# A change to a kernel

A Trainium2 kernel in raw Bass. Each change is traced through the code before it is run; then its result is given, and at the end why.

## The inputs

From the reference program:

~~~python
D_MODEL = 1024
BATCH = 1
SEQ = 256
DEPTH = 2
N_MEM = 256
EPS = 1e-6
A_WIDTH = 512
CONV_WIDTH = 3
POOL_WINDOWS = (2, 4, 8, 16)
POOL_GROUP = 128
B_WIDTH = 512
C_HEADS = 8
C_LATENT = 128
C_HEAD_DIM = 64
IDX_HEADS = 8
IDX_DIM = 64
DSA_TOPK_MAX = 256
Q_BLOCK = 128
REL_BUCKETS = 32
REL_MAX_DIST = 128
D_HEADS = 4
D_KEY = 128
D_VAL = 128
CHUNK = 64
X_HEADS = 4
X_HEAD_DIM = 256
N_KEYS = 128
N_EXPERTS = 16384
PEER_HEADS = 8
PEER_QDIM = 256
PEER_HALF = 128
PEER_TOPK = 16
PEER_BLOCK = 128
EVEN_SPLITS = (512, 512, 512, 512)
ODD_SPLITS = (1024, 128, 512, 64, 8, 512, 512, 512, 512)
EVEN_IN = 2048
ODD_IN = 3784
MIX_WIDTH = 1024
BLOCK = 128
MLA_HEADS = 8
MLA_Q_LORA = 256
MLA_KV_LORA = 128
MLA_NOPE = 64
MLA_ROPE = 32
MLA_V = 64
ROPE_BASE = 10000.0
DIL_HEADS = 8
DIL_HEAD_DIM = 64
DIL_PATTERNS = ((128, 1), (512, 4), (2048, 16))
SWA_Q_HEADS = 16
SWA_KV_HEADS = 2
SWA_HEAD_DIM = 64
SWA_WINDOW = 128
D_FF = -(-8 * D_MODEL // (3 * 256)) * 256
N_ODD = DEPTH // 2
def setup_inputs(seed=0):
    out = dict(first_inputs(seed))
    for name, value in second_inputs(seed + 1).items():
        if name != "x":
            out[name + "_2"] = value
    return out
def setup_inputs(seed=0):
    import zlib
    import numpy as np
    out = dict(_drawn_inputs(seed))
    spreads = {}
    factors = {'even_pool_scale': 2.901,
     'odd_kv_norm': 8.0,
     'odd_hg_norm': 6.684,
     'mem_norm': 5.988,
     'xattn_norm': 7.456,
     'peer_norm': 4.487,
     'e_q_norm_2': 7.498,
     'e_kv_norm_2': 4.002,
     'ffn_norm_2': 2.745,
     'o_sinks_2': 3.558}
    for name, (base, spread) in spreads.items():
        noise = np.random.default_rng([zlib.crc32(name.encode()), seed]).standard_normal(out[name].shape)
        drawn = base * np.exp(spread * noise) if base else spread * noise
        out[name] = __import__('jax').numpy.asarray(drawn.astype(out[name].dtype))
    for name, factor in factors.items():
        out[name] = (out[name] * factor).astype(out[name].dtype)
    return out
~~~

## The kernel

This version passes the check below. Parts that the changes do not touch are left out, as marked.

~~~python
from contextlib import ExitStack
import concourse.bass as bass
from concourse import mybir
import numpy as np
P = 128
T = 256
NT = T // P
D = 1024
DC = D // P
EPS = 1e-6
BLK = 1024
SLOTS = 2
NBUF = 4
BANKS = 4
ALL_BANKS = 8
# ... lines 16 to 19 left out
N_KEYS = 128
# ... lines 21 to 26 left out
F32 = mybir.dt.float32
F32R = mybir.dt.float32r
U32 = mybir.dt.uint32
ALU = mybir.AluOpType
ACT = mybir.ActivationFunctionType
AX = mybir.AxisListType
VECS = [("mix_norm", 16), ("xattn_norm", 16), ("peer_norm", 16), ("mem_norm", 8), ("final_norm", 8),
        ("attn_norm_2", 16), ("ffn_norm_2", 16), ("final_norm_2", 8), ("even_conv_w", 12),
        ("even_pool_scale", 4), ("odd_kv_norm", 1), ("odd_hg_norm", 4), ("hgrn_gamma", 8),
        ("e_q_norm_2", 2), ("e_kv_norm_2", 1)]
VOFF, _n = {}, 0
for _name, _w in VECS:
    VOFF[_name] = _n
    _n += _w
NVEC = _n
CST = {"ident": 0, "ones": 128, "iota": 256}
NCST = 384
NORMS = [("mix0", DC, "mix_norm", 0), ("mem", DC, "mem_norm", 0), ("x0", DC, "xattn_norm", 0),
         ("peer0", DC, "peer_norm", 0), ("mix1", DC, "mix_norm", 8), ("x1", DC, "xattn_norm", 8),
         ("peer1", DC, "peer_norm", 8), ("mix2", DC, "attn_norm_2", 0), ("final", DC, "final_norm", 0),
         ("ffn0", DC, "ffn_norm_2", 0), ("mix3", DC, "attn_norm_2", 8), ("ffn1", DC, "ffn_norm_2", 8),
         ("final2", DC, "final_norm_2", 0)]
NORM_NO = {n[0]: i for i, n in enumerate(NORMS)}
GATHERED = [n[0] for n in NORMS if n[0] != "x0"]
GATHERS = DC - 2
ADDS = {"mix0": "even_out", "x0": "x0o", "peer0": None, "mix1": "odd_out", "x1": "x1o", "peer1": None,
        "mix2": "e_out", "ffn0": "ffn0d", "mix3": "o_out", "ffn1": "ffn1d"}
def attention_items(kind):
    heads = {"x0": 4, "x1": 4, "dsa": 8, "mla": 16, "swa": 16}[kind]
    return [(h, tt) for h in range(heads) for tt in range(NT)]
ATT_LAG_PT, ATT_LAG_O = 3, 6
ATT_LAG_OT = ATT_LAG_O + 2
DEEP = 4
# ... lines 60 to 66 stand in the diff
PEER_RAW = 4
RAW = {"mix0": [("even_in", m) for m in range(16)], "peer0": [("peer0q", m) for m in range(PEER_RAW)], "peer1": [("peer1q", m) for m in range(PEER_RAW)],
       "mix1": [("odd_in", m) for m in (CKV, *HF, *HQ[0:2])], "x1": [("x1q", m) for m in range(8)],
       "mix2": [("mla_in", m) for m in range(13)], "mix3": [("swa_in", m) for m in range(9)],
       "ffn0": [("ffn0gu", m, s) for m in range(FC) for s in range(2)],
       "ffn1": [("ffn1gu", m, s) for m in range(FC) for s in range(2)]}
RAW_KEYS = {key for keys in RAW.values() for key in keys}
REWRITTEN = ["peer0", "mix1", "peer1"]
def plan_groups():
    groups, blocks = [], []
    def g(key, reader):
        groups.append((key, "dve" if key in RAW_KEYS else reader))
    def lin(name, n, reader, per=1):
        for m in range(n):
            g((name, m), reader)
            for b in range(per):
                blocks.append(((name, m, b), (name, m)))
    def att(kind, reader):
        items = attention_items(kind)
        for i in range(len(items) + ATT_LAG_O):
            if i < len(items):
                g((kind, "S", i), reader)
            if 0 <= i - ATT_LAG_PT < len(items):
                g((kind, "PT", i - ATT_LAG_PT), "act")
            if 0 <= i - ATT_LAG_O < len(items):
                g((kind, "O", i - ATT_LAG_O), "dve")
            if i - ATT_LAG_OT == len(items) // 2 - 1:
                for tt in range(NT):
                    g((kind, "OT", tt, 0), "both")
        for tt in range(NT):
            g((kind, "OT", tt, 1), "both")
    def norm(name):
        g(("norm", name), "act")
# ... lines 100 to 166 left out
    def scores(tt):
        for h in range(8):
            g(("is", tt, h), "act")
# ... lines 170 to 263 left out
def build_stacks(nc, x, mem, vecs, cst, w_stream, iw_w, sinks, rel_bias, c_cnt, c_neg, c_masks, c_bucket,
# ... lines 265 to 267 left out
    BNO = {key: n for n, (key, _) in enumerate(blocks)}
# ... lines 269 to 275 left out
    bank_of, before, holder, turn = [], [], {}, 0
    for n, (key, _) in enumerate(groups):
        turned = ("peer0turned", "peer1turned")
        turn = BANKS + key[1] if key[0] in ("peer0slotT", "peer1slotT") else key[1] if key[0] in turned else \
# ... lines 280 to 284 left out
    with ExitStack() as ctx:
        def sb(name, shape, dt=F32):
            return ctx.enter_context(nc.sbuf_tensor(name, shape, dt))
        def sem(name):
            return ctx.enter_context(nc.semaphore(name))
# ... lines 290 to 350 left out
        _, ml_kB, ml_roots = stage(("ml_before", [MEM0], F32), ("ml_kB", [2, 4, 256], F32), ("ml_roots", [3, 256], F32))
        sw_q, sw_k, sw_v, sw_bias, sw_own = stage(
            ("sw_q", [8, 256], F32), ("sw_k", [2, 256], F32), ("sw_v", [2, 128], F32), ("sw_bias", [32, 256], F32),
            ("sw_own", [2, 128], F32))
        ff_s, ff_f, ff_g, ff_u, ff_aH, ff_aL = stage(
            ("ff_s", [2, 256], F32), ("ff_f", [2, 256], F32), ("ff_g", [2, 256], F32), ("ff_u", [2, 256], F32),
            ("ff_aH", [FC, 256], F32R), ("ff_aL", [FC, 256], F32R))
        sb("arena", [P, 32768])
        (sq,) = stage(("sq", [DC, T], F32))
        (onehot,) = stage(("onehot", [16, P], F32))
        act_in, wgtH, wgtL = stage(("act_in", [4, T], F32), ("wgtH", [2, T], F32R), ("wgtL", [2, T], F32R))
        sb("shared", [P, DC * T])
        hn2 = sb("hn", [P, 2, DC, T], F32R)
        hnH, hnL = hn2[:, 0], hn2[:, 1]
        ring = sb("ring", [P, SLOTS, 2 * BLK])
        wH, wL = sb("wH", [P, NBUF, BLK], F32R), sb("wL", [P, NBUF, BLK], F32R)
        act_out = sb("act_out", [P, 2, T])
        root_sb, mem_root = act_out[:, 0, :], act_out[:, 1, :]
        vec = sb("vec", [P, NVEC])
        con = sb("con", [P, NCST])
        iww = sb("iww", [P, DC, 8])
        snk = sb("snk", [P, 16])
        rb = sb("rb", [32, 8])
        slotT = sb("slotT", [P, 3, T])
        small = sb("small", [P, 96])
        eps = small[:, 80:81]
        lbv = sb("lbv", [P, 24])
        psum = [ctx.enter_context(nc.psum_tensor(f"bank{i}", [P, 512], F32)) for i in range(ALL_BANKS)]
        psacc = psum[BANKS:]
        rel_dram = nc.dram_tensor("rel_table", [8, 512], F32, kind="Internal").ap()
        relb_dram = nc.dram_tensor("relb_rows", [P, 8, 512], F32, kind="Internal").ap()
        h_dram = nc.dram_tensor("h_parked", [2, P, DC, T], F32, kind="Internal").ap()
        act_dram = nc.dram_tensor("act_parked", [N_KEYS, P, T], F32, kind="Internal").ap()
# ... lines 384 to 389 stand in the diff
            return vec[:, VOFF[name] + c:VOFF[name] + c + 1]
        def spread(ap, axis, n):
            u = ap.unsqueeze(axis)
            shape = list(u.shape)
            shape[axis] = n
            return u.broadcast_to(shape)
        group_done = sem("group_done")
        read_by = {"act": sem("read_by_act"), "dve": sem("read_by_dve")}
        bank_high = sem("bank_high")
        slot_in = [sem(f"slot_in{i}") for i in range(SLOTS)]
        w_high, w_low = sem("w_high"), sem("w_low")
        v_done = sem("v_done")
        values, highs = sem("values"), sem("highs")
        sq_done, hn_done, gathered = sem("sq_done"), sem("hn_done"), sem("squares_gathered")
        chain_v, chain_a = sem("chain_v"), sem("chain_a")
        x_in, mem_in, con_in, cst_in, cnt_in, odd_in_s, rb_in, ml_in, sw_in = [
            sem(n) for n in ("x_in", "mem_in", "tables_in", "small_weights_in", "cnt_in", "odd_consts_in", "relb_in", "mla_consts_in",
                             "swa_bias_in")]
        h_parked, h_back_in, kv_back_in = [sem(n) for n in ("h_parked", "h_back_in", "x1_kv_back_in")]
        kv_parked = [sem(f"x1_kv_parked{i}") for i in range(2)]
        zero_done, ev_y, pooled = sem("zero_done"), sem("ev_y"), sem("pooled")
        att_logits, att_probs = sem("att_logits"), sem("att_probs")
        tops, exps, picks = sem("tops"), sem("exps"), sem("picks")
        onehots, weighted, wgt_high, wgt_low = [sem(n) for n in ("onehots", "weighted", "wgt_high", "wgt_low")]
        u_done, u_read, g_done, g_read = [sem(n) for n in ("u_done", "u_read", "g_done", "g_read")]
        u_cross, u_acted = sem("u_cross_part_copied"), sem("u_wide_acted")
        act_parked = [sem(f"act_parked{i}") for i in range(2)]
        act_back = [sem(f"act_back{i}") for i in range(4)]
        act_sums, dve_sums = sem("act_sums"), sem("dve_sums")
        bucket_in, table_out, rows_out = [sem(n) for n in ("bucket_in", "rel_table_out", "relb_rows_out")]
        lb_max, lb_exp = sem("lb_max"), sem("lb_exp")
        hg_sig, hg_ln, hg_diff, hg_exp, hg_prod = [sem(n) for n in ("hg_sig", "hg_ln", "hg_diff", "hg_exp", "hg_prod")]
# ... lines 422 to 445 left out
        def split_high(eng, b, i=0):
# ... lines 447 to 459 left out
            eng.activation(wH[:, b % NBUF, :], raw(b), ACT.Copy).then_inc(w_high, 1)
        pools = [range(BNO[("peer0q", 8, 0)], BNO[("x1k", 4, 0)]),
                 range(BNO[("peer1q", 8, 0)], BNO[("peer1u", 0)] + AHEAD - 9)]
        def split_low(eng, b, i=0):
            if isinstance(i, int) and any(b in (r.start, r.stop) for r in pools):
                eng.wait_ge(w_low, b)
            eng.wait_ge(w_high, i * 4 + (b + 1))
            eng.tensor_tensor(wL[:, b % NBUF, :], raw(b), wH[:, b % NBUF, :].bitcast(F32),
                              ALU.subtract).then_inc(w_low, 1)
# ... lines 469 to 485 left out
        def filled(eng, key, feeding=True):
# ... lines 487 to 489 left out
            return psum[bank_of[NO[key]]]
# ... lines 491 to 516 left out
        def added(eng, name, c=DC - 1):
            if name in ("peer0", "peer1"):
                read_of(eng, (name + "turned", c), eng is not act_engine)
# ... lines 520 to 534 left out
        def _(sp):
# ... lines 536 to 542 left out
            with sp.Fori(1, npairs // SLOTS) as i:
# ... lines 544 to 552 left out
        def _(pool):
# ... lines 554 to 564 left out
            def park(l):
                pool.wait_ge(read_by["dve"], rank[NO[(f"x{l}o", DC - 1)]])
                pool.dma_start(h_dram[l], h).then_inc(h_parked, 16)
                fed[id(pool)] = [pools[l].start, split_low, lambda b: b in pools[l]]
# ... lines 569 to 580 left out
                b0 = BNO[(f"peer{l}u", 0)]
                assert fed[id(pool)][0] == b0 + NBUF
                del fed[id(pool)]
                for b in range(b0 + NBUF, pools[l].stop):
                    split_low(pool, b)
# ... lines 586 to 638 left out
        def _(pe):
            at = [0]
            stands = [0]
            def bank(key):
# ... lines 643 to 646 left out
                return psum[bank_of[n]]
            def reused(n):
                if before[n] is not None:
# ... lines 650 to 665 left out
            def norm(name, parts, ready, base):
                ps = bank(name)
                for c, part in enumerate(parts):
                    pe.wait_ge(ready, base + c + 1)
                    last = pe.matmul(ps[:, 0:T], ones, part, start=(c == 0), stop=(c == len(parts) - 1))
# ... lines 671 to 688 left out
            def lin(name, ms, src, nk=DC, per=1, width=P, first=None, ready=None, norm_of=None, parts=None, open_groups=LEAD):
                ms = list(ms)
                parts = list(parts or range(nk))
                lead = ms[0:open_groups] if first is not None else []
                summed = bank(("norm", norm_of)) if lead and norm_of and norm_of not in ("mix1", "mix2") else None
                held = [bank((name, m)) for m in lead]
                for k in parts if lead else []:
                    if summed is not None and k == 2:
                        sums_of(norm_of, summed)
# ... lines 698 to 732 left out
            def spin(turns):
# ... lines 734 to 736 left out
                for _ in range(turns):
                    pe.matmul(psum[bank_of[n]][:, :], wH[:, b % NBUF, 0:P], wH[:, b % NBUF, 0:512], start=True, stop=True)
# ... lines 739 to 804 left out
            def peer(l):
# ... lines 806 to 826 left out
                n0, b0 = NO[(p + "slotT", 0)], BNO[(p + "u", 0)]
# ... lines 828 to 831 left out
                def acts(i, c):
                    if isinstance(i, int) and 4 * i + c < BANKS:
                        evacuated(c)
                    else:
                        pe.wait_ge(u_read, i * 4 + (l * N_KEYS + c + 1 - BANKS))
                    pe.wait_ge(w_low, i * 4 + (b0 + c + 1))
                    blk = both((wH, wL), FULL, (b0 + c) % NBUF)
                    for k in range(DC):
                        last = product(psum[c % BANKS][:, 0:T], both(blk, FULL, slice(k * P, (k + 1) * P)),
                                       both(hn, FULL, k), k == 0, k == DC - 1)
                    last.then_inc(u_done, 1)
                def wide_acts(i, c):
                    pe.wait_ge(u_read, i * 4 + (l * N_KEYS + c + 1 - BANKS))
                    pe.wait_ge(w_low, i * 4 + (b0 + c + 1))
                    high, low = both((wH, wL), FULL, (b0 + c) % NBUF)
                    bank2 = psum[c % BANKS][:, :].rearrange("p (a b) -> p a b", a=2)
# ... lines 848 to 853 left out
                def tokens(i, j):
                    if not isinstance(i, int):
                        pe.wait_ge(g_read, i * 4 + (l * T // 4 + j + 1 - BANKS))
                    elif j >= NT:
                        evacuated(BANKS + j)
# ... lines 859 to 861 left out
                        last = pe.matmul(psacc[j][:, m * P:(m + 1) * P], onehot[:, k, :], onehot[:, 8 + k, :],
                                         start=True, stop=True)
                    last.then_inc(g_done, 1)
                def outs(i, c):
                    pe.wait_ge(wgt_low, i * 4 + (l * N_KEYS + c + 1))
                    pe.wait_ge(w_low, i * 4 + (b0 + N_KEYS + c + 1))
                    blk = both((wH, wL), FULL, (b0 + N_KEYS + c) % NBUF)
                    for tt in range(NT):
                        for half in range(2):
                            last = product(psacc[2 * tt + half][:, :],
                                           both(wgt, FULL, c % 2, slice(tt * P, (tt + 1) * P)),
                                           both(blk, FULL, slice(half * 512, (half + 1) * 512)),
                                           isinstance(i, int) and (i, c) == (0, 0), False)
                    last.then_inc(v_done, 1)
                for j in range(4):
                    acts(0, j)
                with pe.Fori(1, AHEAD // 4 - 1) as i:
                    for j in range(4):
                        acts(i, j)
                for j in range(2):
                    acts(0, AHEAD - 4 + j)
                for tt in range(NT):
                    ps = bank((p + "slotT", tt))
                    pe.wait_ge(picks, NT * l + tt + 1)
                    for k, src in enumerate((pr_g[tt], pr_i1[tt], pr_i2[tt])):
                        last = pe.transpose(ps[:, k * P:(k + 1) * P], src.rearrange("p a b -> p (a b)"), ident)
                    last.then_inc(group_done, 1)
                for j in range(2):
                    acts(0, AHEAD - 2 + j)
                for j in range(4):
                    wide_acts(0, AHEAD + j)
                    tokens(0, j)
                with pe.Fori(1, T // 16) as i:
# ... lines 895 to 903 stand in the diff
                with pe.Fori(1, N_KEYS // 4) as i:
                    for j in range(4):
                        outs(i, j)
                stands[0] = b0 + 2 * N_KEYS
                for half in range(2):
                    for by in (act_sums, dve_sums):
                        pe.wait_ge(by, 2 * l + half + 1)
                    for c in range(4 * half, 4 * half + 4):
                        ps = bank((p + "turned", c))
                        for tt in range(NT):
                            last = pe.transpose(ps[:, tt * P:(tt + 1) * P], sums[:, tt, c * P:(c + 1) * P], ident)
                        last.then_inc(group_done, 1)
            def ffn(l):
                f = f"ffn{l}"
                pairs = [(m, s) for m in range(FC) for s in range(2)]
                summed = bank(("norm", f))
                held = [bank((f + "gu", m, s)) for m, s in pairs[0:LEAD]]
                for k in range(DC):
                    if k == 2:
                        sums_of(f, summed)
                    for (m, s), ps in zip(pairs, held):
                        blk = w((f + "gu", m, s))
                        if (m, s) == (0, 0):
                            normed(f, k)
                        last = product(ps[:, 0:T], both(blk, FULL, slice(k * P, (k + 1) * P)), both(hn, FULL, k),
                                       k == 0, k == DC - 1)
                        if k == DC - 1:
                            last.then_inc(group_done, 1)
                for m, s in pairs[LEAD:]:
                    ps = bank((f + "gu", m, s))
                    blk = w((f + "gu", m, s))
                    for k in range(DC):
# ... lines 936 to 971 left out
            def scores(tt):
                for hd in range(8):
                    r = slice(64 * (hd % 2), 64 * (hd % 2) + 64)
                    ps = bank(("is", tt, hd))
# ... lines 976 to 992 left out
            for tt in range(NT):
                ps = bank(("iw", tt))
                for k in range(DC):
                    for part in hn:
                        last = pe.matmul(ps[:, 0:8], part[:, k, tt * P:(tt + 1) * P].bitcast(F32), iww[:, k, :],
                                         start=(k == 0 and part is hn[0]), stop=(k == DC - 1 and part is hn[1]))
# ... lines 999 to 1113 left out
        def _(act):
# ... lines 1115 to 1124 left out
            def root(key, n, dst=root_sb, cols=T, bias=eps):
                if key[0] == "norm" and key[1] not in ("mem", "x0"):
# ... lines 1127 to 1129 left out
                    ps = psum[bank_of[NO[key]]]
# ... lines 1131 to 1134 left out
            def high(dst, src, key=None):
# ... lines 1136 to 1140 left out
                act.activation(dst, src, ACT.Copy).then_inc(highs, 1)
            def high_of(key, dst, scale=1.0, src=lambda ps: ps[:, 0:T]):
                ps = filled(act, key)
                act.activation(dst, src(ps), ACT.Copy, scale=scale).then_inc(bank_high, 1)
            def squares(name, then=None):
# ... lines 1146 to 1151 left out
                for c in range(DC):
# ... lines 1153 to 1160 left out
                    if name in RAW:
                        act.activation(raw_rows(name)[0][:, c, :], h[:, c, :], ACT.Copy,
# ... lines 1163 to 1171 left out
                if name in REWRITTEN:
                    for c in range(DC):
                        splits[0] += 1
                        act.wait_ge(values, splits[0])
                        act.activation(hnH[:, c, :], sq[:, c, :], ACT.Copy).then_inc(highs, 1)
# ... lines 1177 to 1190 left out
            def copy(key, dst, rows=P, cols=T, scale=1.0):
                ps = take(key)
                act.activation(dst, ps[0:rows, 0:cols], ACT.Copy, scale=scale).then_inc(read_by["act"], 1)
            def attention(kind):
# ... lines 1195 to 1201 left out
                for i in range(len(items) + ATT_LAG_O):
# ... lines 1203 to 1228 left out
                    if 0 <= j < len(items):
# ... lines 1230 to 1234 left out
                        act.activation(att_PT[:, j % DEEP, 0:span], ps[:, 0:span], ACT.Copy).then_inc(read_by["act"], 1)
# ... lines 1236 to 1255 left out
            def peer(l):
                p = f"peer{l}"
                squares(p)
                for b in range(2):
                    for m in PEER_MS[b]:
                        if m < PEER_RAW:
                            high(pr_q[0][:, m, :], pr_raw[:, m, :], (p + "q", m))
                        else:
                            high_of((p + "q", m), pr_q[0][:, m, :])
                    if b and l == 0:
                        copy(("x1k", 0), x1_k[:, 0, :])
                    for tt in range(NT):
                        for f in range(2):
                            copy((p + "s", tt, b, f),
                                 pr_s[:, tt, 8 * b + 4 * f:8 * b + 4 * f + 4, :].rearrange("p a b -> p (a b)"), cols=512)
                if l == 0:
                    for m in range(1, 8):
                        if m >= 2:
                            act.wait_ge(kv_parked[m % 2], 16 * (m // 2))
                        copy(("x1k", m), x1_k[:, m % 2, :])
                    for hh in range(2):
                        for tt in range(NT):
                            if hh:
                                act.wait_ge(kv_parked[tt], 16 * 5)
                            copy(("x1v", hh, tt), x1_v[:, tt, :], cols=512)
                feed(act, NO[(p + "slotT", 0)])
                b0 = BNO[(p + "u", 0)]
                assert fed[id(act)][0] == b0 + NBUF
                def acted(i, c):
                    act.wait_ge(u_done, i * 4 + (l * N_KEYS + c + 1))
                    if l or not isinstance(i, int) or 4 * i + c >= 2:
                        act.wait_ge(act_parked[c % 2], i * 32 + 16 * (l * N_KEYS // 2 + c // 2))
                    act.activation(act_out[:, c % 2, :], psum[c % BANKS][:, 0:T],
                                   ACT.Gelu_apprx_tanh).then_inc(u_read, 1)
                    split_high(act, b0 + NBUF + c, i)
                    act.wait_ge(u_read, i * 4 + (l * N_KEYS + c + 1))
                    act.dma_start(act_dram[bass.ds(i * 4 + c, 1)].rearrange("a p t -> p a t"),
                                  act_out[:, c % 2, :].unsqueeze(1)).then_inc(act_parked[c % 2], 16)
# ... lines 1294 to 1304 stand in the diff
                def gated(i, j):
                    act.wait_ge(g_done, i * 4 + (l * T // 4 + j + 1))
                    act.activation(gates[:, :, bass.ds(i * 16 + 4 * j, 4)],
                                   psacc[j][:, :].rearrange("p (t n) -> p n t", t=4), ACT.Copy).then_inc(g_read, 1)
                def acts_back(i, c):
                    act.wait_ge(act_parked[c % 2], i * 32 + 16 * (l * N_KEYS // 2 + c // 2 + 1))
                    act.dma_start(act_in[:, c % 4, :].unsqueeze(1), act_dram[bass.ds(i * 4 + c, 1)].rearrange(
                        "a p t -> p a t")).then_inc(act_back[c % 4], 16)
                def weights_high(i, c):
                    act.wait_ge(weighted, i * 4 + (l * N_KEYS + c + 1))
                    if not isinstance(i, int) or 4 * i + c >= 2:
                        act.wait_ge(v_done, i * 4 + (l * N_KEYS + c - 1))
                    act.activation(wgtH[:, c % 2, :].unsqueeze(1), gates[:, bass.ds(i * 4 + c, 1), :],
                                   ACT.Copy).then_inc(wgt_high, 1)
                for j in range(4):
                    acted(0, j)
                with act.Fori(1, AHEAD // 4 - 2) as i:
                    for j in range(4):
                        acted(i, j)
                for j in range(2):
                    acted(0, AHEAD - 8 + j)
                for tt in range(NT):
                    act.wait_ge(tops, NT * l + tt + 1)
                    act.activation(pr_e[tt], pr_e[tt], ACT.Exp).then_inc(exps, 1)
                for j in range(4):
                    acted(0, AHEAD - 6 + j)
                for tt in range(NT):
                    ps = take((p + "slotT", tt))
                    act.activation(slotT[:, :, tt * P:(tt + 1) * P], ps[:, 0:3 * P].rearrange("p (a b) -> p a b", a=3),
                                   ACT.Copy).then_inc(read_by["act"], 1)
                for j in range(2):
                    acted(0, AHEAD - 2 + j)
                act.wait_ge(h_parked, 16 * (l + 1))
                for buf in kv_parked:
                    act.wait_ge(buf, 16 * 6)
                with act.Fori(0, T // 16) as i:
# ... lines 1341 to 1356 stand in the diff
                    split_high(act, b0 + N_KEYS + 3 + c)
                with act.Fori(0, N_KEYS // 4 - 2) as i:
                    for j in range(4):
                        weights_high(i, 4 + j)
                        acts_back(i, 8 + j)
                        split_high(act, b0 + N_KEYS + 6 + j, i)
                for c in range(N_KEYS - 5, N_KEYS - 1):
                    weights_high(0, c + 1)
                    if c + 3 < N_KEYS:
                        split_high(act, b0 + N_KEYS + 3 + c)
                for b in range(b0 + 2 * N_KEYS, b0 + 2 * N_KEYS + 3):
                    split_high(act, b)
                fed[id(act)][0] = b0 + 2 * N_KEYS + 3
                act.activation(small[:, 83:84], eps, ACT.Sqrt)
                act.wait_ge(v_done, (l + 1) * N_KEYS)
                for half in range(2):
                    act.activation(sums[:, 0, half * 512:(half + 1) * 512], psacc[half][:, :],
                                   ACT.Copy).then_inc(act_sums, 1)
            def ffn(l):
                f = f"ffn{l}"
                squares(f)
                for m in range(FC):
                    read_of(act, (f + "gu", m, 0))
                    act.activation(ff_s[:, m % 2, :], ff_g[:, m % 2, :], ACT.Silu).then_inc(silu_made, 1)
                    if m:
                        feed(act, NO[(f + "gu", m - 1, 1)])
                        act.wait_ge(acts_made, l * FC + m)
                        act.activation(ff_aH[:, m - 1, :], ff_f[:, (m - 1) % 2, :], ACT.Copy).then_inc(highs, 1)
                feed(act, NO[(f + "gu", FC - 1, 1)])
                act.wait_ge(acts_made, (l + 1) * FC)
                act.activation(ff_aH[:, FC - 1, :], ff_f[:, (FC - 1) % 2, :], ACT.Copy).then_inc(highs, 1)
            def raw_high(c):
                act.activation(hnH[:, c, :], h[:, c, :], ACT.Copy, scale=raw_gain("mix0", c)).then_inc(highs, 1)
# ... lines 1390 to 1411 left out
            act.activation(rel_rows[0:8], ps[0:8, :], ACT.Copy).then_inc(read_by["act"], 1)
# ... lines 1413 to 1448 left out
            def scores(tt):
                for hd in range(8):
                    ps = take(("is", tt, hd), feeding=False)
# ... lines 1452 to 1476 left out
            feed(act, NO[("is", 1, 0)])
# ... lines 1478 to 1536 left out
        def _(dve):
            links, reads, splits = [0], [0], [0]
            fed[id(dve)] = [0, split_low, lambda b: not any(b in r for r in pools)]
# ... lines 1540 to 1550 left out
            def low(dst, src, part):
                splits[0] += 1
                dve.wait_ge(highs, splits[0])
                return dve.tensor_tensor(dst, src, part.bitcast(F32), ALU.subtract)
            def low_of(key, dst, part, src=lambda ps: ps[:, 0:T]):
                ps = take(key)
                dve.wait_ge(bank_high, both_no[key] + 1)
                dve.tensor_tensor(dst, src(ps), part.bitcast(F32), ALU.subtract).then_inc(read_by["dve"], 1)
# ... lines 1559 to 1604 left out
            def gather(name, c):
                if name in GATHERED and 0 < c < DC - 1:
# ... lines 1607 to 1609 left out
                    dve.tensor_tensor(sq[:, 0, :], sq[:, 0, :], sq[:, c, :], ALU.add).then_inc(gathered, 1)
            def add(name, nxt):
                for m in range(DC):
                    ps = take((ADDS[name], m))
                    dve.tensor_tensor(h[:, m, :], h[:, m, :], ps[:, 0:T], ALU.add).then_inc(read_by["dve"], 1)
# ... lines 1615 to 1617 left out
            def attention(kind):
# ... lines 1619 to 1626 left out
                for i in range(len(items) + ATT_LAG_O):
                    if i < len(items):
# ... lines 1629 to 1638 left out
                        else:
# ... lines 1640 to 1643 left out
                            if kind == "dsa":
                                dve.scalar_tensor_tensor(L[:, 0:span], ps[:, 0:span], scale, bias, ALU.mult,
                                                         ALU.add).then_inc(read_by["dve"], 1)
# ... lines 1647 to 1650 left out
                            last = dve.tensor_tensor_reduce(L[:, 0:span], logits, bias, turned, least, ALU.add, ALU.min, nmax)
# ... lines 1652 to 1667 left out
            def peer(l):
# ... lines 1669 to 1671 left out
                b0 = BNO[(p + "u", 0)]
                def one_split(goes=True):
# ... lines 1674 to 1676 left out
                    if b < b0 + AHEAD - 2:
                        split_low(dve, b)
# ... lines 1679 to 1719 left out
                for tt in range(NT):
# ... lines 1721 to 1724 left out
                    link(dve.tensor_tensor(cand, spread(v[:, :, 0, :], 3, KTOP), spread(v[:, :, 1, :], 2, KTOP),
                                           ALU.add))
# ... lines 1727 to 1738 left out
                    for s, (pos, dst) in enumerate(((pr_paf, pr_i1[tt]), (pr_pbf, pr_i2[tt]))):
                        link(dve.tensor_tensor(eq, spread(pos, 3, KTOP), ranks, ALU.is_equal))
                        one_split(l == 0 or tt == 1)
                        link(dve.tensor_tensor(eq, eq, spread(ix[:, :, s, :], 2, KTOP), ALU.mult))
                        one_split(l == 0 or tt == 1)
                        link(dve.tensor_reduce(dst, eq, AX.X, ALU.add))
                        one_split(l == 0 or tt == 1)
                feed(dve, NO[(p + "slotT", 0)])
                for b in range(max(fed[id(dve)][0], pools[l].stop), b0 + AHEAD - 2):
                    split_low(dve, b)
                for tt in range(NT):
                    dve.wait_ge(exps, NT * l + tt + 1)
                    link(dve.tensor_reduce(small[:, 32:40], pr_e[tt], AX.X, ALU.add))
                    link(dve.reciprocal(small[:, 40:48], small[:, 32:40]))
                    dve.tensor_tensor(pr_g[tt], pr_e[tt], spread(small[:, 40:48], 2, KTOP),
                                      ALU.mult).then_inc(picks, 1)
                    dve.wait_ge(picks, NT * l + tt + 1)
                for b in range(b0 + AHEAD - 2, b0 + AHEAD + 2):
                    split_low(dve, b)
                read_of(dve, (p + "slotT", 1), feeding=False)
                def rows(i, j):
                    if not isinstance(i, int) or j >= 2:
                        dve.wait_ge(g_done, i * 4 + (l * T // 4 + j - 1))
                    for m in range(4):
                        k = (4 * j + m) % 8
                        tok = i * 16 + (4 * j + m)
                        dve.tensor_scalar(onehot[:, k, :], iota, slotT[:, 2, bass.ds(tok, 1)], None, ALU.is_equal)
                        last = dve.tensor_scalar(onehot[:, 8 + k, :], iota, slotT[:, 1, bass.ds(tok, 1)],
                                                 slotT[:, 0, bass.ds(tok, 1)], ALU.is_equal, ALU.mult)
                    last.then_inc(onehots, 1)
                def weigh(i, c):
                    dve.wait_ge(act_back[c % 4], i * 16 + 16 * (l * N_KEYS // 4 + c // 4 + 1))
                    row = gates[:, bass.ds(i * 4 + c, 1), :]
                    dve.tensor_tensor(row, act_in[:, c % 4, :].unsqueeze(1), row, ALU.mult).then_inc(weighted, 1)
                def weights_low(i, c):
                    dve.wait_ge(wgt_high, i * 4 + (l * N_KEYS + c + 1))
                    dve.tensor_tensor(wgtL[:, c % 2, :].unsqueeze(1), gates[:, bass.ds(i * 4 + c, 1), :],
# ... lines 1776 to 1783 stand in the diff
                        split_low(dve, b0 + POOLED - 1)
                    split_low(dve, b0 + POOLED + j)
                    summed(0, AHEAD + j)
                with dve.Fori(1, T // 16) as i:
                    for j in range(4):
                        rows(i, j)
                        split_low(dve, b0 + POOLED + j, i)
                        summed(i, AHEAD + j)
                with dve.Fori(0, (N_KEYS - AHEAD - T // 4) // 4 - 1) as i:
                    for j in range(4):
                        split_low(dve, b0 + POOLED + T // 4 + j, i)
                        summed(i, AHEAD + T // 4 + j)
                dve.wait_ge(g_read, (l + 1) * T // 4)
# ... lines 1797 to 1805 stand in the diff
                        weights_low(i, 1 + j)
                        split_low(dve, b0 + N_KEYS + 3 + j, i)
                for c in range(N_KEYS - 4, N_KEYS - 1):
                    if c + 2 < N_KEYS:
                        weigh(0, c + 2)
                    weights_low(0, c + 1)
                    if c + 3 < N_KEYS:
                        split_low(dve, b0 + N_KEYS + 3 + c)
                for b in range(b0 + 2 * N_KEYS, b0 + 2 * N_KEYS + 3):
                    split_low(dve, b)
                fed[id(dve)][0] = b0 + 2 * N_KEYS + 3
                dve.wait_ge(v_done, (l + 1) * N_KEYS)
                for half in range(2):
                    dve.tensor_copy(sums[:, 1, half * 512:(half + 1) * 512], psacc[2 + half][:, :]).then_inc(dve_sums, 1)
                dve.wait_ge(h_back_in, 16 * (l + 1))
                for c in range(DC):
                    ps = take((p + "turned", c), False)
                    dve.tensor_tensor(h[:, c, :], h_back[:, c, :], ps[:, 0:T], ALU.add).then_inc(read_by["dve"], 1)
                    gather("mix2" if l else "mix1", c - 1)
                    raw_lower("mix2" if l else "mix1", c - 1)
                raw_lower("mix2" if l else "mix1", DC - 1)
            def cross(l):
                x = f"x{l}"
                rms(x)
                if l == 0:
                    dve.wait_ge(table_out, 16)
                else:
                    for m in range(8):
                        scaled((x + "q", m), x_q[:, m, :], X_SCALE).then_inc(read_by["dve"], 1)
                attention(x)
                add(x, f"peer{l}")
            def ffn(l):
                f = f"ffn{l}"
# ... lines 1839 to 1854 left out
                add(f, "final2" if l else "mix3")
# ... lines 1856 to 1860 left out
            for b in range(LEAD):
                split_low(dve, b)
# ... lines 1863 to 1885 left out
            for k in range(4):
                s = 1 << k
                lo = 2 * s - 1
                link(dve.tensor_tensor(ev_sum[k][:, k:4, lo:272], prev[:, k:4, lo:272], prev[:, k:4, lo - s:272 - s],
                                       ALU.add))
# ... lines 1891 to 1902 left out
            def gated(j):
                link(dve.scalar_tensor_tensor(ev_z[:, j, :], ev_cu[:, j, 1:257], V("even_conv_w", 4 + j),
                                              ev_z[:, j, :], ALU.mult, ALU.add))
                link(dve.scalar_tensor_tensor(ev_z[:, j, :], ev_cu[:, j, 2:258], V("even_conv_w", 8 + j),
                                              ev_z[:, j, :], ALU.mult, ALU.add))
# ... lines 1908 to 1930 left out
            add("mix0", "x0")
            dve.wait_ge(lb_exp, 1)
            link(dve.tensor_tensor(lbv[:, 16:20], lbv[:, 8:12], lbv[:, 12:16], ALU.add))
            link(dve.reciprocal(lbv[:, 20:24], lbv[:, 16:20]))
            link(dve.tensor_tensor(lbv[:, 0:4], lbv[:, 8:12], lbv[:, 20:24], ALU.mult))
            link(dve.tensor_scalar(lbv[:, 4:8], lbv[:, 0:4], -1.0, 1.0, ALU.mult, ALU.add))
# ... lines 1937 to 1950 left out
            for hd in range(4):
                last = dve.tensor_scalar(hg_f[:, hd * T:(hd + 1) * T], hg_f[:, hd * T:(hd + 1) * T],
                                         lbv[:, 4 + hd:5 + hd], lbv[:, hd:hd + 1], ALU.mult, ALU.add)
            link(last)
            dve.tensor_scalar(hg_k, hg_f.rearrange("p (a b) -> p a b", a=4), -1.0, 1.0, ALU.mult,
                              ALU.add).then_inc(hg_prod, 1)
# ... lines 1957 to 1960 left out
            link(dve.tensor_tensor_scan(hg_A, hg_ones, hg_f, 0.0, ALU.mult, ALU.add))
# ... lines 1962 to 2001 left out
            def weighed(tt):
                sc = od_sc[:, tt, 0:(tt + 1) * P]
                for hd in range(8):
                    read_of(dve, ("is", tt, hd), feeding=False)
                    if hd == 0:
                        dve.tensor_scalar(sc, relevance(tt, hd), od_iw[:, tt, 0:1], None, ALU.mult).then_inc(rel_used, 1)
                    else:
                        dve.scalar_tensor_tensor(sc, relevance(tt, hd), od_iw[:, tt, hd:hd + 1], sc, ALU.mult,
                                                 ALU.add).then_inc(rel_used, 1)
                    dve.wait_ge(rel_used, tt * 8 + hd + 1)
                link(dve.tensor_tensor(sc, sc, od_neg[:, tt, 0:(tt + 1) * P], ALU.add))
# ... lines 2013 to 2018 left out
            def chosen(tt):
                sc, sel, neg = [b[:, tt, 0:(tt + 1) * P] for b in (od_sc, od_sel, od_neg)]
                link(dve.tensor_scalar(sel, sc, -3.2e38, None, ALU.is_lt))
                link(dve.tensor_scalar(sel, sel, -1.0, -NEG, ALU.add, ALU.mult))
                link(dve.tensor_tensor(sel, sel, neg, ALU.add))
# ... lines 2024 to 2090 left out
            add("mix1", "x1")
# ... lines 2092 to 2128 left out
            link(dve.tensor_tensor(ml_k[r, :, :], spread(ml_t[r, 0, :], 1, 8), spread(ml_t[r, 1, :], 1, 8), ALU.add))
# ... lines 2130 to 2139 left out
            for hd in range(8):
# ... lines 2141 to 2144 left out
                dve.tensor_tensor(ml_q[r, hd, :], ml_t[r, 0, :], ml_t[r, 1, :], ALU.add).then_inc(mla_qk, 1)
                dve.wait_ge(mla_qk, hd + 1)
            attention("mla")
            add("mix2", "ffn0")
# ... lines 2149 to 2157 left out
            add("mix3", "ffn1")
# ... lines 2159 to 2178 left out
    onehot = (np.arange(32)[:, None] == bucket[None, :]).astype(f)
# ... lines 2180 to 2196 left out
def _weight_stream(a):
    def cut(wt, cols, width=P):
        part = wt[:, cols]
        return part.reshape(-1, P, part.shape[1]).transpose(1, 0, 2).reshape(P, -1)
# ... lines 2201 to 2320 left out
~~~

## The check

Each version is built for the chip and then run in the instruction-level simulator with its race detector on. The run must end, and the outputs must be finite and agree with the reference within bounds. A version can fail by a data race, a semaphore race, a deadlock, NaN or inf, wrong values, a read of memory that it has not written, or a refusal by the build. The simulator fills memory that was never written with NaN and refuses most reads of bytes that still belong to an earlier tile. The race detector takes semaphore waits and drains, with what follows from them, as order. Queue order serves between TensorE's matmuls and transposes, except in the row-tile case below; on another engine it does not order a compute instruction's write after an earlier compute instruction's read, whatever the distance. It also counts as data races, when nothing orders them, two engines on one PSUM bank and 32-partition quadrant, reads included; two matmuls from different row tiles of one tiling mode into one bank and quadrant; and two Pool instructions in which different Q7 cores both read or both write the same 16 partitions, the cores being counted from each operand's start partition. A wait on an engine's compute instruction covers its earlier compute instructions. Most reads of SBUF or PSUM bytes last written under another tensor's name are refused, padding included.

## Change 1, to the kernel above

~~~diff
--- before.py
+++ after.py
@@ -60,7 +60,7 @@
 ROWS = [("x0v", 0), ("x0v", 1), ("x1v", 0), ("x1v", 1), ("vb",)]
 AHEAD = 40
 POOLED = AHEAD + 3
-WIDE = N_KEYS - AHEAD
+WIDE = N_KEYS - 4 - AHEAD
 LEAD = 3
 PEER_MS = range(9), range(9, 16)
 CKV, IK, IQ, HQ, HF, HG = 8, 9, range(10, 14), range(14, 18), range(18, 22), range(22, 26)
@@ -384,6 +384,7 @@
         x1k_dram = nc.dram_tensor("x1k_parked", [P, 8, T], F32, kind="Internal").ap()
         x1v_dram = nc.dram_tensor("x1v_parked", [P, 2, 1024], F32, kind="Internal").ap()
         FULL = slice(None)
+        cross_part = act_in[:, 2:4, :]
         hn, memn, pr_q, wgt = (hnH, hnL), (memH, memL), (pr_qH, pr_qL), (wgtH, wgtL)
         ident, ones, iota = con[:, 0:128], con[:, 128:256], con[:, 256:384]
         def V(name, c):
@@ -895,9 +896,11 @@
                     for j in range(4):
                         wide_acts(i, AHEAD + j)
                         tokens(i, j)
-                with pe.Fori(0, (N_KEYS - AHEAD - T // 4) // 4) as i:
+                with pe.Fori(0, (N_KEYS - AHEAD - T // 4) // 4 - 1) as i:
                     for j in range(4):
                         wide_acts(i, AHEAD + T // 4 + j)
+                for c in range(N_KEYS - 4, N_KEYS):
+                    acts(0, c)
                 pe.wait_ge(g_read, (l + 1) * T // 4)
                 for j in range(4):
                     outs(0, j)
@@ -1294,11 +1297,11 @@
                 def wide_acted(i, c):
                     n = l * WIDE + c - AHEAD
                     act.wait_ge(u_done, i * 4 + (l * N_KEYS + c + 1))
-                    act.wait_ge(act_parked[c % 2], i * 32 + 16 * (l * N_KEYS // 2 + c // 2))
-                    act.activation(act_out[:, c % 2, :], psum[c % BANKS][:, T:2 * T], ACT.Copy).then_inc(u_cross, 1)
+                    act.activation(cross_part[:, c % 2, :], psum[c % BANKS][:, T:2 * T], ACT.Copy).then_inc(u_cross, 1)
                     split_high(act, b0 + NBUF + c, i)
                     act.wait_ge(u_read, i * 4 + (l * N_KEYS + c + 1))
-                    act.activation(act_out[:, c % 2, :], act_out[:, c % 2, :], ACT.Gelu_apprx_tanh).then_inc(u_acted, 1)
+                    act.wait_ge(act_parked[c % 2], i * 32 + 16 * (l * N_KEYS // 2 + c // 2))
+                    act.activation(act_out[:, c % 2, :], cross_part[:, c % 2, :], ACT.Gelu_apprx_tanh).then_inc(u_acted, 1)
                     act.wait_ge(u_acted, i * 4 + (n + 1))
                     act.dma_start(act_dram[bass.ds(i * 4 + c, 1)].rearrange("a p t -> p a t"),
                                   act_out[:, c % 2, :].unsqueeze(1)).then_inc(act_parked[c % 2], 16)
@@ -1341,16 +1344,18 @@
                     for j in range(4):
                         wide_acted(i, AHEAD + j)
                         gated(i, j)
-                for j in range(4):
+                for j in range(2):
                     acts_back(0, j)
                 with act.Fori(0, (N_KEYS - AHEAD - T // 4) // 4 - 1) as i:
                     for j in range(4):
                         wide_acted(i, AHEAD + T // 4 + j)
+                for j in range(2, 4):
+                    acts_back(0, j)
                 for j in range(2):
                     weights_high(0, j)
                     acts_back(0, 4 + j)
                 for c in range(N_KEYS - 4, N_KEYS):
-                    wide_acted(0, c)
+                    acted(0, c)
                 for c in range(1, 3):
                     weights_high(0, c + 1)
                     acts_back(0, c + 5)
@@ -1776,8 +1781,8 @@
                                       wgtH[:, c % 2, :].bitcast(F32).unsqueeze(1), ALU.subtract).then_inc(wgt_low, 1)
                 def summed(i, c):
                     dve.wait_ge(u_cross, i * 4 + (l * WIDE + c - AHEAD + 1))
-                    both_parts = act_out[:, c % 2, :]
-                    dve.tensor_tensor(both_parts, psum[c % BANKS][:, 0:T], both_parts, ALU.add).then_inc(u_read, 1)
+                    dve.tensor_tensor(cross_part[:, c % 2, :], psum[c % BANKS][:, 0:T], cross_part[:, c % 2, :],
+                                      ALU.add).then_inc(u_read, 1)
                 for j in range(4):
                     rows(0, j)
                     if j == 0:
@@ -1797,9 +1802,8 @@
                 for j in range(2):
                     weigh(0, j)
                 weights_low(0, 0)
-                for c in range(N_KEYS - 4, N_KEYS):
-                    split_low(dve, b0 + c + 3)
-                    summed(0, c)
+                for b in range(b0 + N_KEYS - 1, b0 + N_KEYS + 3):
+                    split_low(dve, b)
                 with dve.Fori(0, N_KEYS // 4 - 1) as i:
                     for j in range(4):
                         weigh(i, 2 + j)
~~~

### Trace

1. The hunks in order.
- `WIDE` goes from 88 to 84; it is the per-layer stride of `u_cross` and `u_acted`.
- `cross_part = act_in[:, 2:4, :]` is a new [P, 2, T] view of SBUF.
- PE: the last wide loop has 5 trips instead of 6, then `acts(0, c)` for c = 124..127.
- ACT `wide_acted`: the PSUM copy goes to `cross_part`, the `act_parked` wait moves after the `u_read` wait, and Gelu reads `cross_part` and writes `act_out`.
- ACT tail: `acts_back` 0 and 1 come before the last wide loop, 2 and 3 after it; the last four blocks use `acted`.
- DVE `summed`: reads and writes `cross_part` in place.
- DVE tail: four bare `split_low` calls replace `split_low` plus `summed`.

2. Counts of `WIDE`. Wide blocks on PE are 40..43 (first group), 44..103 (`Fori(1, 16)`), and 104..123 (five trips). That is 84 = 128 - 4 - 40. ACT runs 104..123 in `Fori(0, 24 // 4 - 1)`, five trips, and DVE's printed loop also has five. For l = 1, c = 40 the `u_cross` target is 84 + 1 = 85, the first increment of the second layer. The counts agree.

3. The narrow tail. `acts(0, 124)` waits `u_read` >= l*128 + 121, so block 120, the last user of bank 0, has been read. It waits `w_low` >= b0 + 125. The DVE loops before the tail end at split b0 + 43 + 64 + 19 = b0 + 126, and the tail issues b0 + 127..b0 + 130, the same four as before. `acted(0, 124)` waits `u_done` 125, then `act_parked[0]` >= 16*(64l + 62), so parked block 122 has left `act_out[0]`. It increments `u_read` once, as the removed `summed` did. Could the tail deadlock? `weights_high(0, 0)` needs `weigh(0, 0)`, which needs `act_back[0]` and `g_read`. DVE then needs `act_back[1]`, `wgt_high` and the high splits issued by `wide_acted` and `acted`. PE needs `w_low` up to b0 + 128. No cycle appears.

4. Reuse of `cross_part` by itself. Block 42's Copy writes row 0 again. Block 40's Gelu read is covered by `act.wait_ge(u_acted, i * 4 + (n + 1))`, and block 40's DVE access by the wait on `u_read`. Gelu's write of `act_out[:, c % 2, :]` follows the `act_parked` wait, so the DMA of block c - 2 is done. Operands are plain fp32 SBUF and PSUM, legal for ACT and DVE.

5. `acts_back(0, 2)` and `acts_back(0, 3)` overwrite the rows of `cross_part` by DMA. The last Gelu reads are blocks 122 and 123; the `u_acted` waits on the ACT queue, before each one's DMA, cover them. `acts_back` 0 and 1 touch rows 0 and 1 only. The split of that loop closes.

6. Who else owns the bytes of `act_in`? The declarations are `(sq,) = stage(("sq", [DC, T], F32))`, `(onehot,) = stage(("onehot", [16, P], F32))`, and `act_in, wgtH, wgtL = stage(("act_in", [4, T], F32), ...)`, followed by `sb("shared", [P, DC * T])`. The body of `stage` is left out, so the layout is tested by space. Per partition, the printed `sb` tensors are: arena 131072, shared 8192, hn 16384, ring 16384, wH and wL 32768, act_out 2048, vec 544, con 1536, iww 256, snk 64, rb 32, slotT 3072, small 384, lbv 96. The sum is 212832 bytes. The Trainium skill's SBUF page gives about 208 KiB usable, so almost nothing remains. Each of these three stages is 8192 bytes, exactly the size of `shared`: 8*256, 16*128, and 1024 + 512 + 512 floats. They cannot have separate space. The padding entry `ml_before` also shows that each `stage` call begins at a common base. The three stages therefore lie over `shared`, one on another.

7. Byte ranges. `act_in` rows 2 and 3 are floats 512..767 and 768..1023. `onehot` row k starts at float 128k, so rows 4, 5 lie under `cross_part[:, 0]` and rows 6, 7 under `cross_part[:, 1]`. Is `onehot` alive during wide blocks 40..103? DVE `rows(i, j)` has `k = (4 * j + m) % 8`; odd j gives k = 4..7. PE `tokens` multiplies `onehot[:, k, :]` by `onehot[:, 8 + k, :]`. Both run between the wide blocks. In the old order `act_in` was first written by `acts_back`, after the last `gated` wait on `g_done`, when every one-hot had been used. The new view brings that first write forward into the life of `onehot`.

8. First trip, l = 0. ACT copies block 40's cross part into floats 512..767 and increments `u_cross`. DVE has issued `rows(0, 0)` (rows 0..3), then `summed(0, 40)` waits `u_cross` >= 1, adds, and increments `u_read` to 41. DVE next runs `rows(0, 1)`: i is an int and j < 2, so it has no `g_done` wait. It writes `onehot` rows 4 and 5, the same floats. ACT meanwhile runs `split_high`, waits `u_read` >= 41 and reads `cross_part[:, 0, :]` for Gelu. That wait covers the add, which precedes the one-hot write. Nothing makes `rows(0, 1)` wait for `u_acted`, and nothing makes Gelu wait for `onehots`. The write and the read are unordered.

9. Block 41 clashes as well. ACT's Copy into floats 768..1023 waits only on `u_done` 42, while `rows(0, 1)` writes `onehot` rows 6 and 7; DVE meets `u_cross` 2 only afterwards, in `summed(0, 41)`. Two writes on two engines are unordered. PE's `tokens(0, 1)` reads the same rows after its own `u_done` for block 41 has let ACT write them. A middle trip, j = 1 of i = 8, repeats this. On some schedules Gelu would also meet bytes written under the name `onehot`, and the values would be damaged; both follow from the same missing order.

10. Weighing. Counts, banks, tail and split order close. The overlay of `cross_part` on `onehot` rows 4..7 does not, and block 40 of the first layer already meets it. The lack of order holds on every schedule, so the race detector should report it; refusal of a read under another name is the nearest rival, since `rows(0, 1)` may land before Gelu reads. The forecast is a data race in SBUF between the vector engine's one-hot writes and the activation engine's accesses to `cross_part`.

Verdict before the run: it fails with a data race (chance of passing: 4 in 100).

### Result

The version failed with a data race.

~~~text
RaceCondition: Single-core race (core 0)
WRITE(onehot) without proper synchronization with prior op WRITE(act_in) which is DVE instruction #619, but this WRITE is only synchronized with DVE instructions through #607.
Prior Instruction I-17617 : DVE TensorTensor wait:S[u_cross_part_copied]>=1 out=[dt.float32@act_in_set+512:[[1024, 128], [1, 256]]] in=[dt.float32@bank0_set:[[512, 128], [1, 256]], dt.float32@act_in_set+512:[[1024, 128], [1, 256]]] op=AluOpType.add  update:S[u_read]++1
Current Instruction I-17618 : DVE TensorScalarPtr out=[dt.float32@onehot_set+512:[[2048, 128], [1, 128]]] in=[dt.float32@con_set+256:[[384, 128], [1, 128]], dt.float32@slotT_set+516:[[768, 128], [1, 1]]] op0=AluOpType.is_equal reverse0=False op1=AluOpType.bypass reverse1=False apply_transpose=False is_tensor_scalar_addr=False is_scalar_tensor_tensor=False is_tensor_tensor_scan=False negate_second_output=False 
~~~

## Why change 1 failed

Another version passed the same check. Against the failing version (the hunks that bear on the fault; one other is left out):

~~~diff
--- before.py
+++ after.py
@@ -1294,14 +1294,17 @@
                     act.wait_ge(u_read, i * 4 + (l * N_KEYS + c + 1))
                     act.dma_start(act_dram[bass.ds(i * 4 + c, 1)].rearrange("a p t -> p a t"),
                                   act_out[:, c % 2, :].unsqueeze(1)).then_inc(act_parked[c % 2], 16)
-                def wide_acted(i, c):
+                def wide_acted(i, c, part):
                     n = l * WIDE + c - AHEAD
                     act.wait_ge(u_done, i * 4 + (l * N_KEYS + c + 1))
-                    act.activation(cross_part[:, c % 2, :], psum[c % BANKS][:, T:2 * T], ACT.Copy).then_inc(u_cross, 1)
+                    if part is act_out:
+                        act.wait_ge(act_parked[c % 2], i * 32 + 16 * (l * N_KEYS // 2 + c // 2))
+                    act.activation(part[:, c % 2, :], psum[c % BANKS][:, T:2 * T], ACT.Copy).then_inc(u_cross, 1)
                     split_high(act, b0 + NBUF + c, i)
                     act.wait_ge(u_read, i * 4 + (l * N_KEYS + c + 1))
-                    act.wait_ge(act_parked[c % 2], i * 32 + 16 * (l * N_KEYS // 2 + c // 2))
-                    act.activation(act_out[:, c % 2, :], cross_part[:, c % 2, :], ACT.Gelu_apprx_tanh).then_inc(u_acted, 1)
+                    if part is not act_out:
+                        act.wait_ge(act_parked[c % 2], i * 32 + 16 * (l * N_KEYS // 2 + c // 2))
+                    act.activation(act_out[:, c % 2, :], part[:, c % 2, :], ACT.Gelu_apprx_tanh).then_inc(u_acted, 1)
                     act.wait_ge(u_acted, i * 4 + (n + 1))
                     act.dma_start(act_dram[bass.ds(i * 4 + c, 1)].rearrange("a p t -> p a t"),
                                   act_out[:, c % 2, :].unsqueeze(1)).then_inc(act_parked[c % 2], 16)
@@ -1342,13 +1345,13 @@
                     act.wait_ge(buf, 16 * 6)
                 with act.Fori(0, T // 16) as i:
                     for j in range(4):
-                        wide_acted(i, AHEAD + j)
+                        wide_acted(i, AHEAD + j, act_out)
                         gated(i, j)
                 for j in range(2):
                     acts_back(0, j)
                 with act.Fori(0, (N_KEYS - AHEAD - T // 4) // 4 - 1) as i:
                     for j in range(4):
-                        wide_acted(i, AHEAD + T // 4 + j)
+                        wide_acted(i, AHEAD + T // 4 + j, late_part)
                 for j in range(2, 4):
                     acts_back(0, j)
                 for j in range(2):
@@ -1779,25 +1782,25 @@
                     dve.wait_ge(wgt_high, i * 4 + (l * N_KEYS + c + 1))
                     dve.tensor_tensor(wgtL[:, c % 2, :].unsqueeze(1), gates[:, bass.ds(i * 4 + c, 1), :],
                                       wgtH[:, c % 2, :].bitcast(F32).unsqueeze(1), ALU.subtract).then_inc(wgt_low, 1)
-                def summed(i, c):
+                def summed(i, c, part):
                     dve.wait_ge(u_cross, i * 4 + (l * WIDE + c - AHEAD + 1))
-                    dve.tensor_tensor(cross_part[:, c % 2, :], psum[c % BANKS][:, 0:T], cross_part[:, c % 2, :],
+                    dve.tensor_tensor(part[:, c % 2, :], psum[c % BANKS][:, 0:T], part[:, c % 2, :],
                                       ALU.add).then_inc(u_read, 1)
                 for j in range(4):
                     rows(0, j)
                     if j == 0:
                         split_low(dve, b0 + POOLED - 1)
                     split_low(dve, b0 + POOLED + j)
-                    summed(0, AHEAD + j)
+                    summed(0, AHEAD + j, act_out)
                 with dve.Fori(1, T // 16) as i:
                     for j in range(4):
                         rows(i, j)
                         split_low(dve, b0 + POOLED + j, i)
-                        summed(i, AHEAD + j)
+                        summed(i, AHEAD + j, act_out)
                 with dve.Fori(0, (N_KEYS - AHEAD - T // 4) // 4 - 1) as i:
                     for j in range(4):
                         split_low(dve, b0 + POOLED + T // 4 + j, i)
-                        summed(i, AHEAD + T // 4 + j)
+                        summed(i, AHEAD + T // 4 + j, late_part)
                 dve.wait_ge(g_read, (l + 1) * T // 4)
                 for j in range(2):
                     weigh(0, j)
~~~

`cross_part = act_in[:, 2:4, :]` covers floats 512..1023 of a staging area that also holds `onehot`, whose rows 4..7 are the same floats. I-17617 is DVE's in-place add of `summed(0, 40)`, released by `u_cross` 1 and writing `act_in_set+512`. Next on the queue, I-17618 is `rows(0, 1)`: j = 1 gives k = 4, and 4*128 = 512. At j < 2 `rows` has no wait, so DVE is covered only through #607, not #619. The rule comes from the message: queue order on DVE did not order this write after the earlier write.

The passing kernel held the cross part in `act_out`, and `act_in` was first written by `acts_back`, after the last `gated` wait.

The repair passes `act_out` for blocks 40..103 and `late_part`, whose declaration is left out, only from 104. ACT's first late Copy follows all `gated` waits on `g_done`, and DVE's late add waits for that Copy. The overlapping use is gone, so this is a cure.

A chip could be harmed too (not run): Gelu of block 40 reads those floats with nothing holding back `rows(0, 1)`, and ACT's Copy of block 41 writes rows 6 and 7 unordered with the one-hots. The Trainium skill's overview says engines run in parallel, synchronised only by semaphores.

The trace in hindsight. Step 7 decided it: rows 4..7 of `onehot` lie under `cross_part`, and `rows(0, 1)` runs between wide blocks; step 8 found the exact place. Step 10 is false in "between the vector engine's one-hot writes and the activation engine's accesses": the reported pair is two DVE instructions, the add and the next one-hot write. Step 8 passed over that pair with "the add, which precedes the one-hot write". The recount holds: 212832 bytes, splits up to b0 + 126, `WIDE` 84. Step 6 inferred the overlay because the body of `stage` is left out; the message settles it with offset 512 in both sets. The clash of step 9 is absent from the passing version, whose early blocks use `act_out`.

To carry over. When a scratch view moves to an earlier point in a staging area shared by several names, list which other name owns those bytes then, and check each neighbouring write, on the same vector queue as well, for a wait.
